# A change to a kernel

A Trainium2 kernel in raw Bass. Each change is traced through the code before it is run; then its result is given, and at the end why.

## The inputs

From the reference program:

~~~python
D_MODEL = 1024
BATCH = 1
SEQ = 256
DEPTH = 2
CHUNK = 64
QBLK = 128
EPS = 1e-6
A_HEADS = 8
A_HEAD_DIM = 64
A_WIDTH = A_HEADS * A_HEAD_DIM
A_DECAY_LORA = 64
A_AAA_LORA = 64
A_GATE_LORA = 128
A_GN_EPS = 64e-5
A_DECAY_SCALE = 0.6065306597126334
A_SHIFT_COLS = 3 * A_WIDTH + A_DECAY_LORA + A_AAA_LORA + A_GATE_LORA
A_SPLIT_POINTS = (A_WIDTH, 2 * A_WIDTH, 3 * A_WIDTH, 3 * A_WIDTH + A_DECAY_LORA,
                  3 * A_WIDTH + A_DECAY_LORA + A_AAA_LORA)
B_HEADS = 8
B_HEAD_DIM = 64
B_WIDTH = B_HEADS * B_HEAD_DIM
C_HEADS = 4
C_QK_DIM = 64
C_V_DIM = 2 * C_QK_DIM
C_QK_COLS = C_HEADS * 2 * C_QK_DIM
C_WIDTH = C_HEADS * C_V_DIM
ROPE_THETA = 500000.0
C_ROT_DIMS = C_QK_DIM // 4
N_BRANCHES = 3
D_FF = 2816
CONV_WIDTH = 3
GROUP_POINTS = (A_SHIFT_COLS,
                A_SHIFT_COLS + 3 * B_WIDTH,
                A_SHIFT_COLS + 3 * B_WIDTH + 2 * C_QK_COLS + C_WIDTH)
IN_COLS = GROUP_POINTS[2] + N_BRANCHES * D_MODEL
def setup_inputs(seed: int = 0) -> dict:
    key = jax.random.key(seed)
    ks = iter(jax.random.split(key, 40))
    nrm = lambda shape, scale: scale * jax.random.normal(next(ks), shape, jnp.float32)
    L, D = DEPTH, D_MODEL
    return {
        'x': nrm((BATCH, SEQ, D), 1.0),
        'norm_mix_g': 1.0 + nrm((L, D), 0.02),
        'norm_ffn_g': 1.0 + nrm((L, D), 0.02),
        'w_in': nrm((L, D, IN_COLS), D ** -0.5),
        'rwkv_mu': jax.random.uniform(next(ks), (L, A_SHIFT_COLS), jnp.float32),
        'rwkv_w0': nrm((L, A_WIDTH), 0.5),
        'rwkv_w_up': nrm((L, A_DECAY_LORA, A_WIDTH), 0.5 * A_DECAY_LORA ** -0.5),
        'rwkv_a0': nrm((L, A_WIDTH), 0.5),
        'rwkv_a_up': nrm((L, A_AAA_LORA, A_WIDTH), 0.5 * A_AAA_LORA ** -0.5),
        'rwkv_g_up': nrm((L, A_GATE_LORA, A_WIDTH), A_GATE_LORA ** -0.5),
        'rwkv_k_k': 0.85 + nrm((L, A_WIDTH), 0.05),
        'rwkv_k_a': 1.0 + nrm((L, A_WIDTH), 0.05),
        'rwkv_r_k': nrm((L, A_HEADS, A_HEAD_DIM), 0.1),
        'rwkv_ln_w': 1.0 + nrm((L, A_WIDTH), 0.02),
        'rwkv_ln_b': nrm((L, A_WIDTH), 0.02),
        'diff_lambda': nrm((L, 4, C_QK_DIM), 0.1),
        'diff_subln_g': 1.0 + nrm((L, C_V_DIM), 0.02),
        'w_branch_a': nrm((L, A_WIDTH, D), A_WIDTH ** -0.5),
        'w_branch_b': nrm((L, B_WIDTH, D), B_WIDTH ** -0.5),
        'w_branch_c': nrm((L, C_WIDTH, D), C_WIDTH ** -0.5),
        'w_out': nrm((L, D, D), D ** -0.5),
        'ffn_w_up': nrm((L, D, 2 * D_FF), D ** -0.5),
        'ffn_conv_w': nrm((L, CONV_WIDTH, 2 * D_FF), CONV_WIDTH ** -0.5),
        'ffn_conv_b': nrm((L, 2 * D_FF), 0.02),
        'ffn_w_down': nrm((L, D_FF, D), D_FF ** -0.5),
        'norm_final_g': 1.0 + nrm((D,), 0.02),
    }
def setup_inputs(seed=0):
    import zlib
    import numpy as np
    out = dict(_drawn_inputs(seed))
    spreads = {}
    factors = {'norm_ffn_g': 2.879,
     'rwkv_k_k': 8.0,
     'rwkv_ln_w': 7.148,
     'rwkv_ln_b': 6.401,
     'diff_lambda': 5.249,
     'diff_subln_g': 4.801,
     'ffn_conv_b': 2.954,
     'norm_final_g': 2.794}
    for name, (base, spread) in spreads.items():
        noise = np.random.default_rng([zlib.crc32(name.encode()), seed]).standard_normal(out[name].shape)
        drawn = base * np.exp(spread * noise) if base else spread * noise
        out[name] = __import__('jax').numpy.asarray(drawn.astype(out[name].dtype))
    for name, factor in factors.items():
        out[name] = (out[name] * factor).astype(out[name].dtype)
    return out
~~~

## The kernel

This version passes the check below. Parts that the changes do not touch are left out, as marked.

~~~python
from contextlib import ExitStack
import concourse.bass as bass
from concourse import mybir
F32 = mybir.dt.float32
F32R = mybir.dt.float32r
F16 = mybir.dt.float16
ALU = mybir.AluOpType
ACT = mybir.ActivationFunctionType
AX = mybir.AxisListType
P = 128
T = 256
D = 1024
KT = D // P
C = 128
HD = 64
AH = 8
CH = 4
BW = 512
BT = BW // P
FT = 2816 // P
SLAB = 1024
RING = 4
AHEAD = 3
DECAY_SCALE = 0.6065306597126334
A_SLABS = 14
LEVELS = (16, 32)
DENSE = ([("A", j) for j in range(6)]
# ... lines 28 to 35 left out
A_END = DENSE.index(("A", A_SLABS - 1)) + 1
SLABS = FFN0 + 3 * FT
FU = 4
FTURNS = (FT - 2) // FU
PLAIN_TURNS = 2
RATED_FROM = 2 + PLAIN_TURNS * FU
OUTS, OUT_OF = [], {}
# ... lines 43 to 52 left out
BANK = [0, 1, 2, 5] + [(m - 4) % 3 for m in range(4, len(OUTS) - KT)] + [5, 6, 7, 3] * 2
BEFORE = {m: max(p for p in range(m) if BANK[p] == BANK[m]) for m in range(len(OUTS)) if BANK[m] in BANK[:m]}
EMPTIED = {m: OUTS[:m + 1].count(OUTS[m]) for m in range(len(OUTS))}
WORK = [
# ... lines 57 to 67 left out
def placed(text):
    out, rest = [], list(WORK)
    for word in text.split():
        kind, _, span = word[0], word[0], word[1:]
        if kind == "+":
            for _ in range(int(span or 1)):
                out.append(rest.pop(0))
        else:
            first, _, last = span.partition("-")
            out += [(kind, n) for n in range(int(first), int(last or first) + 1)]
    return out + rest
STEPS = placed(
# ... lines 80 to 83 left out
ACT_STEPS = placed(
# ... lines 85 to 90 left out
DVE_STEPS = placed(
# ... lines 92 to 98 left out
TIMES = {}
ORD = {}
# ... lines 101 to 103 left out
X_STEP = {s: i for i, s in enumerate(s for s in STEPS if s[0] == "dxy" and s[2] < LEVELS[-1])}
X_STEPS = len(X_STEP)
CF = {"ident": (0, 128), "ones": (128, 128), "pad0": (256, 128), "cos": (384, 256), "sin": (640, 256),
      "rowL": (896, 128), "rowR": (1024, 64), "eps": (1088, 1), "gneps": (1089, 1), "kkb": (1090, 1), "kkm": (1098, 1), "kke": (1099, 1),
      "zero": (1091, 1), "quart": (1092, 4)}
NCF = 1100
BASE = 16
CB = {"maskS": (0, 128), "mask64": (128, 128), "skip": (256, 384), "eye64": (640, 64)}
CB.update({f"level{z}": (704 + 64 * i, 64) for i, z in enumerate(LEVELS)})
NCB = 704 + 64 * len(LEVELS)
# ... lines 114 to 118 left out
NPM = _o + _o % 2
UPS = PM["wa_up"][0]
X_PART = [slice(0, 2), slice(2, 4), slice(4, 8)]
HALF = [slice(0, SLAB // 2), slice(SLAB // 2, SLAB)]
NPF = 8 + 8 * FT
ACT_OWN = {"turn": 0, "layer": 16}
DVE_OWN = {"turn": 8, "layer": 124}
class Own:
    def __init__(self, eng, sem, counts):
        self.eng, self.sem, self.counts = eng, sem, counts
        self.base, self.n = 0, 0
    def mark(self, ins):
        ins.then_inc(self.sem, 1)
        self.n += 1
        return self.n
    def wait(self, n=None):
        self.eng.wait_ge(self.sem, self.base + (self.n if n is None else n))
def hybrid_blocks(nc, x_t, w_in, mix_in, ffn_in, fin_in, cf_in, cb_in, y_out):
    DEPTH = w_in.shape[0] // SLABS
    with ExitStack() as ctx:
        def sb(name, shape, dt=F32):
            return ctx.enter_context(nc.sbuf_tensor("sb_" + name, shape, dt))
        def sem(name):
            return ctx.enter_context(nc.semaphore(name))
        raw = sb("raw", [P, RING, SLAB])
        hi = sb("hi", [P, RING, SLAB], F32R)
        lo = sb("lo", [P, RING, SLAB], F32R)
# ... lines 146 to 149 left out
        oh, ol = o2[:, 0, :, :], o2[:, 1, :, :]
# ... lines 151 to 166 left out
        rs = sb("rs", [P, T + 2])
        def cst(name):
            a, n = CF[name]
            return cf[:, a:a + n]
        def unit(i, n=1):
            return rw[:, i * 1024:(i + n) * 1024]
        def tiles(i, n=1):
            return unit(i, n).rearrange("p (c t) -> p c t", t=T)
        R, K, V, KKt, A_, SG = [tiles(i) for i in (0, 1, 2, 4, 5, 6)]
        AR = unit(8, 2).rearrange("p (c h a t) -> p c h a t", c=BT, h=2, a=2)
        SQ, SB = tiles(8), tiles(9)
        PP = rw[:, 10240:10240 + 8 * (C + 1)].rearrange("p (n t) -> p n t", t=C + 1)
        DD, DG = rw[:, 10240:10496], rw[:, 10496:10752]
# ... lines 180 to 182 left out
        KV = unit(6).rearrange("p (q h c n) -> p q h c n", q=2, h=2, c=BT)
        NU = unit(5).rearrange("p (q c h n) -> p q c h n", q=4, c=2, h=2)
        OT = KKt
        GATE_UNIT = (1, 2, 5, 0, 3, 4)
        HF = unit(0, 2).rearrange("p (c t) -> p c t", t=T)
        XSQ = unit(2, 2).rearrange("p (c t) -> p c t", t=T)
        MG = unit(6, 2).rearrange("p (c t) -> p c t", t=T)
        BTMP = unit(8, 2).rearrange("p (b s c t) -> p b s c t", b=2, s=2, t=T)
        TMP = qb[:, 0:2, :]
        RATED = o2[:, :, BT:, :]
        XR = unit(4, 2).rearrange("p (k t) -> p k t", t=T)
        GF = unit(4)
        YT = unit(0, 2).rearrange("p (b n) -> p b n", b=4)
        UM = unit(8).rearrange("p (s t) -> p s t", s=4)
        CV = unit(9).rearrange("p (s t) -> p s t", s=4)
        ABT = inv[:, 0:2048].rearrange("p (c i n) -> p c i n", c=BT, i=4)
        KBT = inv[:, 2048:4096].rearrange("p (c i n) -> p c i n", c=BT, i=4)
        X = inv[:, 4096:5120].rearrange("p (c i n) -> p c i n", c=BT, i=4)
        Y = inv[:, 5120:6144].rearrange("p (c i n) -> p c i n", c=BT, i=4)
        M1 = unit(1).rearrange("p (c i n) -> p c i n", c=BT, i=4)
        BLK = [slice(HD * b, HD * (b + 1)) for b in range(2)]
        OTHER = BLK[::-1]
        HEAD_SUMS = ([(slice(0, P), slice(0, P), slice(0, 512), 0)]
                     + [(to, at, slice(512, 1024), 1) for to, at in zip(BLK, OTHER)])
        QUART = cst("quart")
        BIN, BTMP16 = inv[:, 6144:6400], inv[:, 4096:4224]
        BX, BA = inv[:, 5632:6144], inv[:, 5120:5632]
        BXT = BA
        BOUT = [unit(2)[:, a:a + 512].rearrange("p (n d k) -> p n d k", d=2, k=16) for a in (0, 512)]
        STAY = AB = [inv[:, a:a + 768].rearrange("p (h n) -> p h n", h=2) for a in (0, 4352)]
        LEFT = [inv[:, a:a + 768] for a in (768, 5120)]
        TAKE = [inv[:, 1536:2304], unit(10)[:, 0:768]]
        PARTNER = [tiles(8), tiles(9)]
        PC = inv[:, 2304:3328].rearrange("p (s m n) -> p s m n", s=2, m=2)
        ATC = inv[:, 3328:4352].rearrange("p (s k t) -> p s k t", s=2, k=2)
        OC = inv[:, 4352:5376].rearrange("p (c t) -> p c t", c=CH)
        OSQ = inv[:, 5376:6400].rearrange("p (c t) -> p c t", c=CH)
        psum = ctx.enter_context(nc.psum_tensor("psum", [P, 8, 512], F32))
        bank = [psum[:, i, :] for i in range(8)]
        def banks(b, n=2):
            return psum[:, b:b + n, :]
        def mask(name):
            a, n = CB[name]
            return cb[:, a:a + n]
        def par(name, i=0, n=1):
            a = PM[name][0]
            return pm[:, a + i:a + i + n]
        raw_in = [sem(f"raw_in{i}") for i in range(RING)]
        hi_done = sem("hi_done")
        lo_done = sem("lo_done")
        slab_done = sem("slab_done")
# ... lines 234 to 237 left out
        first_hi, first_lo = sem("first_half_hi"), sem("first_half_lo")
        down_done = sem("down_done")
        zeros_set, zeros_used = sem("zeros_set"), sem("zeros_used")
        ups_in_s = sem("low_rank_in")
        mix_in_s, ffn_in_s = sem("mix_params_in"), sem("ffn_params_in")
        square_done = sem("square_done")
        squared = sem("squared")
        rms_inv = sem("rms_inv")
        split_h, split_l = sem("split_h"), sem("split_l")
        merged_h, merged_l = sem("merged_h"), sem("merged_l")
        x_ready = sem("x_ready")
        mixed_now = sem("mixed_now")
        mixed = sem("mixed")
        partner_in = [sem("query_partners_in"), sem("key_partners_in")]
        gates_ready = sem("gates_ready")
        merged_b, merged = sem("merged_b"), sem("merged")
        y_ready, y_stored = sem("y_ready"), sem("y_stored")
        square_sum = sem("square_sum")
        up_scaled, low_out = sem("up_scaled"), sem("low_out")
        rated_x, rated_h, rated_l = sem("rated_x"), sem("rated_h"), sem("rated_l")
        tap2, conv_done = sem("tap2"), sem("conv_done")
        silu_done, prod_done, prod_h, prod_l = sem("silu_done"), sem("prod_done"), sem("prod_h"), sem("prod_l")
        pe_ = {k: sem("pe_" + k) for k in TIMES
               if k not in ("D", "E", "xs", "gsig", "prepa", "prepb", "rk", "kkn", "kkq", "lora", "gn3", "gn4", "rope",
                            "sel", "sol", "back", "place", "ov")}
        act_ = {k: sem("act_" + k) for k in TIMES
                if k not in ("D", "E", "xs", "norm", "prepa", "prepb", "bon", "mat", "m1", "dxy", "s", "as", "ov",
                             "rope", "gsig", "blk", "sol")}
        dve_ = {k: sem("dve_" + k) for k in TIMES
                if k not in ("D", "E", "xs", "norm", "lora", "up", "kkq", "kk", "natv", "natk", "u", "ov", "o", "gsig",
                             "ct", "cav", "blk")}
        dve_mid = {k: sem("dve_mid_" + k) for k in ("lam", "prepb", "bon", "cs", "crms", "place")}
        act_mid = {k: sem("act_mid_" + k) for k in ("up", "crms")}
        x_done = sem("x_done")
        diagonal_done = sem("first_half_of_inverse_done")
        ones_set = sem("ones_set")
        rates_decayed = sem("rates_decayed")
        act_own_s, dve_own_s = sem("act_own"), sem("dve_own")
        block = ctx.enter_context(nc.Block())
        def n_of(kind, l, k):
            return l * TIMES[kind] + k
        def n_out(l, m):
            return emptied[OUTS[m]], l * OUTS.count(OUTS[m]) + EMPTIED[m]
        OUT_BV, OUT_CV = OUT_OF[DENSE.index(("Bv", 3))][1], OUT_OF[DENSE.index(("Cv", 3))][1]
        OUT_BK, OUT_CQ, OUT_CK, OUT_O = (OUT_OF[DENSE.index(k)][0] for k in (("Bk", 3), ("Cq", 3), ("Ck", 3), ("O", 0)))
        def ahead_in(split, l, i, n):
            split(None, (n + AHEAD) % RING, l * SLABS + 3 * FU * i + n,
                  l * (16 * SLABS // RING) + (16 * 3 * FU // RING) * i + 16 * ((n + AHEAD) // RING + 1))
        def tap(col, k):
            return pf[:, bass.ds(col + k, 1)]
        def gate(g, c, n=1):
            i = GATE_UNIT[2 * g + c // BT]
            return tiles(i)[:, c % BT:c % BT + n, :]
        def on_diagonal(v):
            src = banks(4).rearrange("p h (k n) -> p (h k) n", n=HD)[:, :, BASE * v:BASE * (v + 1)]
            return BIN.rearrange("p (k q) -> p k q", k=16), src
        def nat(c, b):
            return BLK[b ^ (c & 1)]
        def nat_rows(q):
            return q // 2, q % 2
        def a_tile(j):
            if j < 2:
                return (DD, DG)[j][:, :]
            return (K, R, V)[(j - 2) // BT][:, (j - 2) % BT, :]
        @block.sync
        def _(sp):
            sp.dma_start(raw[:, 0, HALF[0]], w_in[0, :, HALF[0]]).then_inc(first_in, 16)
            sp.dma_start(pm[:, 0:UPS], mix_in[0, :, 0:UPS]).then_inc(mix_in_s, 16)
            sp.dma_start(raw[:, 0, HALF[1]], w_in[0, :, HALF[1]]).then_inc(raw_in[0], 16)
            sp.dma_start(x[:, X_PART[2], :], x_t[:, X_PART[2], :]).then_inc(x_in[2], 16)
            for s in (1, 2):
                sp.dma_start(raw[:, s], w_in[s]).then_inc(raw_in[s], 16)
            sp.dma_start(cf[:, :], cf_in).then_inc(const_in, 16)
            sp.dma_start(raw[:, 3], w_in[3]).then_inc(raw_in[3], 16)
            sp.dma_start(cb[:, :], cb_in).then_inc(const_in, 16)
            sp.dma_start(pm[:, UPS:], mix_in[0, :, UPS:]).then_inc(ups_in_s, 16)
            with sp.Fori(1, DEPTH * SLABS // RING + 1) as i:
                for s in range(RING):
                    sp.wait_ge(hi_done, RING * i + (s - RING + 1))
                    sp.wait_ge(lo_done, RING * i + (s - RING + 1))
                    sp.dma_start(raw[:, s], w_in[RING * i + s]).then_inc(raw_in[s], 16)
            for b in range(4):
                sp.wait_ge(y_ready, b + 1)
                sp.dma_start(y_out[b // 2, :, 512 * (b % 2):512 * (b % 2) + 512], YT[:, b, :]).then_inc(y_stored, 16)
            sp.wait_ge(y_stored, 64)
            sp.wait_ge(ups_in_s, 16 * DEPTH + 16)
            sp.wait_ge(mix_in_s, 16 * DEPTH + 16)
            sp.wait_ge(ffn_in_s, 16 * DEPTH + 16)
            for s in range(RING):
                sp.wait_ge(raw_in[s], 16 * (DEPTH * SLABS // RING + 1))
        @block.gpsimd
        def _(pool):
            pool.wait_ge(split_l, KT)
            pool.dma_start(pf[:, :], ffn_in[0]).then_inc(ffn_in_s, 16)
            for l in range(DEPTH):
                pool.wait_ge(act_["kk"], n_of("kk", l, 1))
                pool.memset(BX, 0.0).then_inc(ones_set, 1)
                pool.wait_ge(ones_set, 3 * l + 1)
                for a in range(2):
                    pool.memset(BX[:, BASE * a:BASE * a + 33 * (BASE - 1) + 1:33], 1.0).then_inc(ones_set, 1)
                pool.wait_ge(act_["o"], n_of("o", l, 1))
                for i in range(2):
                    pool.wait_ge(*n_out(l, (OUT_CQ, OUT_CK)[i]))
                    for m in range(2):
                        for b in range(2):
                            to, of = HD * m + 8 * b, HD * m + 8 * (1 - b)
                            pool.dma_start(PARTNER[i][to:to + 8], (qc, kc)[i][of:of + 8, :, :])\
                                .then_inc(partner_in[i], 16)
                if l == DEPTH - 1:
                    pool.wait_ge(rated_l, 2 * DEPTH)
                    pool.dma_start(GF[:, :], fin_in).then_inc(fin_loaded, 16)
                pool.wait_ge(conv_done, l * 2 * FT + 2 * FT)
                pool.dma_start(pf[:, :], ffn_in[l + 1]).then_inc(ffn_in_s, 16)
        @block.tensor
        def _(pe):
            def mm(out, lhsT, rhs, start, stop):
                return pe.matmul(out, lhsT, rhs, start=start, stop=stop, skip_group_check=True)
            def after(sig, kind, l, k):
                if k:
                    pe.wait_ge(sig[kind], n_of(kind, l, k))
            def split_mm(out, w, a, start, stop):
                mm(out, w[0], a[0], start, False)
                mm(out, w[0], a[1], False, False)
                return mm(out, w[1], a[0], False, stop)
            def dense(l, n):
                s, kind = n % RING, DENSE[n][0]
                pe.wait_ge(lo_done, l * SLABS + n + 1)
                for m in OUT_OF[n]:
                    if m in BEFORE and m not in OUT_OF[n - 1]:
# ... lines 367 to 386 left out
                else:
                    m = OUT_OF[n][0]
                    src = (oh, ol) if kind == "O" else (hh, hl)
                    for k in range(KT):
                        cols = slice(k * P, (k + 1) * P)
                        last = split_mm(bank[BANK[m]][:, 0:T], (hi[:, s, cols], lo[:, s, cols]),
                                        (src[0][:, k, :], src[1][:, k, :]), k == 0, k == KT - 1)
                last.then_inc(slab_done, 1)
            def two_slabs(slab, s0_, tiles):
                pe.wait_ge(lo_done, slab + 2)
                for k in range(KT):
                    pe.wait_ge(split_l, tiles + k + 1)
                    for i in range(2):
                        s, cols = (s0_ + i) % RING, slice(k * P, (k + 1) * P)
                        last = split_mm(bank[i][:, 0:T], (hi[:, s, cols], lo[:, s, cols]),
                                        (hh[:, k, :], hl[:, k, :]), k == 0, k == KT - 1)
                        if k == KT - 1:
                            last.then_inc(slab_done, 1)
            def two_of_output(l, n):
                for i in range(2):
                    pe.wait_ge(lo_done, l * SLABS + n + i + 1)
                    m = OUT_OF[n + i][0]
                    if m in BEFORE:
                        pe.wait_ge(*n_out(l, BEFORE[m]))
                for part in (range(0, 6), range(6, KT)):
                    for i in range(2):
# ... lines 413 to 419 left out
                        if part[-1] == KT - 1:
                            last.then_inc(slab_done, 1)
            def first_slab():
                pe.wait_ge(first_lo, 1)
                for k in range(KT):
                    if k == KT // 2:
                        pe.wait_ge(lo_done, 1)
                    pe.wait_ge(split_l, k + 1)
                    cols = slice(k * P, (k + 1) * P)
                    last = split_mm(bank[0][:, 0:T], (hi[:, 0, cols], lo[:, 0, cols]), (hh[:, k, :], hl[:, k, :]),
                                    k == 0, k == KT - 1)
                last.then_inc(slab_done, 1)
            def head_sums(b0, src):
                for b in range(2):
                    for rows, to in zip(BLK, OTHER if b else BLK):
                        last = mm(bank[b0 + b][to, :], cst("ones")[rows, 0:HD], src[rows, b * 512:(b + 1) * 512], True,
                                  True)
                return last
            def norm(n):
                pe.wait_ge(squared, n + 1)
                last = mm(bank[4][:, 0:T], cst("ones"), XSQ[:, 0, :], True, n % 2 == 1)
                if n % 2 == 0:
                    for tok in range(2):
                        last = mm(bank[4][:, T + tok:T + tok + 1], XSQ[:, 0, tok * P:(tok + 1) * P],
                                  cst("ones")[:, 0:1], False, True)
                last.then_inc(pe_["norm"], 1)
# ... lines 446 to 734 left out
            def ffn_up(l, t, n):
                if t == RATED_FROM:
                    pe.wait_ge(rated_l, 2 * l + 2)
                for which in range(2):
                    s, out = (n + which) % RING, bank[2 * (t % 2) + which]
                    pe.wait_ge(lo_done, l * SLABS + n + which + 1)
                    if t > 1:
                        pe.wait_ge(up_scaled, l * 2 * FT + 2 * t + which - 3)
                    tiles_k = [(k, slice(k * P, (k + 1) * P)) for k in range(KT)]
                    if t >= RATED_FROM:
                        for k, cols in tiles_k:
                            mm(out[:, :], hi[:, s, cols], RATED[:, :, k, :], k == 0, False)
                        for k, cols in tiles_k:
                            last = mm(out[:, 0:T], lo[:, s, cols], RATED[:, 0, k, :], False, k == KT - 1)
                    else:
                        for k, cols in tiles_k:
                            last = split_mm(out[:, 0:T], (hi[:, s, cols], lo[:, s, cols]), (hh[:, k, :], hl[:, k, :]),
                                            k == 0, k == KT - 1)
                    last.then_inc(slab_done, 1)
            def ffn_down(l, t, n):
                slab, s, last = l * SLABS + n, n % RING, t == FT - 1
                pe.wait_ge(lo_done, slab + 1)
                pe.wait_ge(prod_l, l * FT + t + 1)
                if l == DEPTH - 1:
                    if t == 0:
                        for tok in range(2):
                            for k in range(KT):
                                mm(bank[4 + 2 * tok + k // 4][:, k % 4 * P:(k % 4 + 1) * P],
                                   x[:, k, tok * P:(tok + 1) * P], cst("ident"), k % 4 == 0, False)
                    for b in range(4):
                        tok, cols = slice(b // 2 * P, (b // 2 + 1) * P), slice(b % 2 * 512, (b % 2 + 1) * 512)
                        out = split_mm(bank[4 + b][:, :], (oh[:, t % 4, tok], ol[:, t % 4, tok]),
                                       (hi[:, s, cols], lo[:, s, cols]), False, last)
                        if b == 3:
                            out.then_inc(slab_done, 1)
                        elif last:
                            out.then_inc(down_done, 1)
                    return
                for c in range(KT):
                    cols = slice(c * P, (c + 1) * P)
                    out = split_mm(bank[4 + c // 2][:, (c % 2) * T:(c % 2 + 1) * T], (hi[:, s, cols], lo[:, s, cols]),
                                   (oh[:, t % 4, :], ol[:, t % 4, :]), t == 0 and c % 2 == 0, False)
                    if c == KT - 1:
                        out.then_inc(slab_done, 1)
                    elif last and c % 2:
                        out.then_inc(down_done, 1)
            pe.wait_ge(zeros_set, 1)
            for n in range(5):
                last = mm(bank[7][:, 0:T], XSQ[:, 0, 0:P], XSQ[:, 0, :], n == 0, n == 4)
            last.then_inc(zeros_used, 1)
            for l in range(DEPTH):
                pe.wait_ge(mix_in_s, 16 * l + 16)
                for s in STEPS:
                    step(l, s)
                two_slabs(l * SLABS + FFN0, FFN0 % RING, l * 2 * KT + KT)
                norm(2 * l + 1)
                ffn_up(l, 1, FFN0 + 2)
                for t in range(2, FT, 2):
                    n = FFN0 + 3 * t - 2
                    ffn_up(l, t, n)
                    ffn_up(l, t + 1, n + 2)
                    ffn_down(l, t - 2, n + 4)
                    ffn_down(l, t - 1, n + 5)
                ffn_down(l, FT - 2, SLABS - 2)
                ffn_down(l, FT - 1, SLABS - 1)
        @block.scalar
        def _(act):
            own = Own(act, act_own_s, ACT_OWN)
            def load_parameters(l):
                act.dma_start(pm[:, 0:UPS], mix_in[l, :, 0:UPS]).then_inc(mix_in_s, 16)
                act.dma_start(pm[:, UPS:], mix_in[l, :, UPS:]).then_inc(ups_in_s, 16)
            def do(out, in_, func, scale=1.0, bias=0.0, **kw):
                return act.activation(out, in_, func, scale=scale, bias=bias, **kw)
            def split(m, s, used, landed):
                act.wait_ge(raw_in[s], landed)
                if used is not None:
                    act.wait_ge(slab_done, used)
                do(hi[:, s, :], raw[:, s, :], ACT.Copy).then_inc(hi_done, 1)
            def ahead(l, n):
                split(n + AHEAD, (n + AHEAD) % RING, l * SLABS + n if n else None,
                      l * (16 * SLABS // RING) + 16 * ((n + AHEAD) // RING + 1))
            def hi_merged(l, cp):
                pair = slice(2 * cp, 2 * cp + 2)
                act.wait_ge(merged, l * (KT // 2) + cp + 1)
                do(oh[:, pair, :], MG[:, pair, :], ACT.Copy).then_inc(merged_h, 1)
            def empty(l, n):
                kind = DENSE[n][0]
# ... lines 822 to 828 left out
                elif kind in ("Bv", "Cv"):
                    act.wait_ge(slab_done, l * SLABS + n + 1)
                    for tt, m in enumerate(OUT_OF[n]):
                        do((vb if kind == "Bv" else vc)[:, tt, :], bank[BANK[m]][:, :], ACT.Copy,
                           scale=rs[:, T + tt:T + tt + 1]).then_inc(emptied["act"], 1)
                elif kind == "BR" and DENSE[n][1] == 2:
                    cp = DENSE[n][2]
# ... lines 836 to 839 left out
                elif kind == "O":
# ... lines 841 to 843 left out
                    act.wait_ge(*n_out(l, OUT_O + c))
                    do(hh[:, c, :], x[:, c, :], ACT.Copy, scale=pf[:, c:c + 1]).then_inc(split_h, 1)
                    if c % 2:
                        do(XSQ[:, c - 1:c + 1, :], x[:, c - 1:c + 1, :], ACT.Square).then_inc(square_done, 1)
            def square(b):
                do(XSQ[:, 2 * b:2 * b + 2, :], x[:, 2 * b:2 * b + 2, :], ACT.Square).then_inc(square_done, 1)
            def norm(n, b=4, w=T + 2):
                act.wait_ge(pe_["norm"], n + 1)
                own.mark(do(rs[:, 0:w], bank[b][:, 0:w], ACT.Ln, scale=1.0 / D, bias=cst("eps")))
                own.wait()
                do(rs[:, 0:w], rs[:, 0:w], ACT.Exp, scale=-0.5).then_inc(rms_inv, 1)
            def natural(to, src):
                to, src = [t.rearrange("p (k par n) -> p k par n", k=2, par=2) for t in (to, src)]
                do(to[:, :, 0, :], src[:, :, 0, :], ACT.Copy)
                for b, o in zip(BLK, OTHER):
                    ins = do(to[o, :, 1, :], src[b, :, 1, :], ACT.Copy)
                return ins
            def step(l, s):
# ... lines 862 to 868 left out
                elif kind == "xs":
                    if c == 0:
                        for b in range(4):
# ... lines 872 to 878 left out
                            for t in (2 * b, 2 * b + 1):
                                do(hh[:, t, :], x[:, t, :], ACT.Copy, scale=par("g", t)).then_inc(split_h, 1)
                            if l and b:
                                square(b - 1)
# ... lines 883 to 911 left out
                elif kind == "upg":
# ... lines 913 to 920 left out
                    own.wait()
                    do(PP, PP, ACT.Exp, scale=-DECAY_SCALE).then_inc(act_["upg"], 1)
                elif kind == "kkq":
                    act.wait_ge(mixed, l * A_SLABS + 6)
# ... lines 925 to 935 left out
                elif kind == "kkn":
                    own.wait()
                    own.mark(do(unit(9), unit(9), ACT.Ln, scale=float(2 ** 20), bias=cst("kke")))
                    own.wait()
                    do(unit(9), unit(9), ACT.Exp, scale=-0.5, bias=cst("kkb")).then_inc(act_["kkn"], 1)
                elif kind == "rk":
                    act.wait_ge(dve_mid["prepb"], n_of("prepb", l, 1))
# ... lines 943 to 950 left out
                elif kind == "sel":
                    act.wait_ge(pe_["blk"], n_of("blk", l, 1))
                    do(on_diagonal(0)[0], on_diagonal(0)[1], ACT.Copy, scale=QUART[:, 0:1]).then_inc(act_["sel"], 1)
                elif kind == "back":
                    act.wait_ge(dve_["sol"], n_of("sol", l, 5))
# ... lines 956 to 988 left out
                elif kind == "kv":
                    act.wait_ge(pe_["kv"], n_of("kv", l, 1))
                    do(KV.rearrange("p q h (k par) n -> p (q h) k par n", par=2)[:, :, :, 0, :],
                       bank[3].rearrange("p (a k n) -> p a k n", a=4, k=2), ACT.Copy).then_inc(act_["kv"], 1)
                elif kind == "u":
                    act.wait_ge(pe_["u"], n_of("u", l, c + 1))
# ... lines 995 to 1008 left out
                elif kind == "gn2":
# ... lines 1010 to 1013 left out
                    own.wait()
                    do(unit(6), unit(6), ACT.Exp, scale=-0.5).then_inc(act_["gn2"], 1)
                    act.preload_act_table_set("sigmoid_and_others")
                elif kind == "gn3":
# ... lines 1018 to 1021 left out
                elif kind == "gn4":
                    act.wait_ge(dve_["gn3"], n_of("gn3", l, 1))
                    do(oh[:, 0:BT, :], OT, ACT.Copy).then_inc(act_["gn4"], 1)
                elif kind == "bz":
                    act.wait_ge(pe_["bz"], n_of("bz", l, c + 1))
# ... lines 1027 to 1029 left out
                elif kind == "btri":
                    act.wait_ge(pe_["btri"], n_of("btri", l, c + 1))
                    do(AB[j][:, :, P:T], bank[4 + 2 * j][:, 0:T].rearrange("p (h n) -> p h n", h=2), ACT.Copy).then_inc(act_["btri"], 1)
                elif kind == "bav":
                    act.wait_ge(pe_["bav"], n_of("bav", l, c + 1))
                    do(oh[:, BT + c, :], bank[7][:, 0:T], ACT.Copy).then_inc(act_["bav"], 1)
                elif kind == "cs":
                    n, keys = ORD[s], P * (s[2] + 1)
# ... lines 1038 to 1044 left out
                elif kind == "ct":
                    act.wait_ge(pe_["ct"], n_of("ct", l, c + 1))
                    do(ATC[:, c % 2, 0, :], bank[7][:, 0:T], ACT.Copy)
                    do(ATC[:, c % 2, 1, P:T], bank[7][:, T:T + P], ACT.Copy).then_inc(act_["ct"], 1)
                elif kind == "cav":
                    act.wait_ge(pe_["cav"], n_of("cav", l, c + 1))
                    do(OC[:, c, :], bank[7][:, 0:T], ACT.Copy)
                    do(OSQ[:, c, :], bank[7][:, 0:T], ACT.Square).then_inc(act_["cav"], 1)
                elif kind == "crms":
# ... lines 1054 to 1057 left out
                    own.wait()
                    do(OSQ[:, :, :], OSQ[:, :, :], ACT.Exp, scale=-0.5).then_inc(act_mid["crms"], 1)
                    act.wait_ge(dve_mid["crms"], n_of("crms", l, 1))
                    do(oh[:, 2 * BT:3 * BT, :], OC[:, :, :], ACT.Copy).then_inc(act_["crms"], 1)
                elif kind == "gsig":
                    act.wait_ge(*n_out(l, OUT_OF[DENSE.index(("G", KT * min(c, 2) + KT - 1))][0]))
# ... lines 1064 to 1072 left out
            def conv(l, t, u, which, col, reuse):
                act.wait_ge(up_scaled, l * 2 * FT + 2 * t + (which + 1))
                if reuse:
                    act.wait_ge(prod_l, l * FT + t + (-1))
                k = 2 * (u % 2) + which
                do(CV[:, k, :], UM[:, k, :], ACT.Identity, scale=tap(col, 2), bias=tap(col, 3)).then_inc(tap2, 1)
            def low_half(l, i, u, which):
                act.wait_ge(slab_done, l * SLABS + 3 * FU * i + (FFN0 + 3 * (u - u % 2) - 1 + 2 * (u % 2) + which))
                k = 2 * (u % 2) + which
                do(UM[:, k, :], bank[k][:, T:2 * T], ACT.Copy).then_inc(low_out, 1)
            def rated_hi(l, b):
                four = slice(4 * b, 4 * b + 4)
                act.wait_ge(rated_x, 2 * l + b + 1)
                do(RATED[:, 0, four, :], XR[:, four, :], ACT.Copy).then_inc(rated_h, 1)
            def silu(l, t, u):
                act.wait_ge(conv_done, l * 2 * FT + 2 * t + 1)
                g = CV[:, 2 * (u % 2), :]
                do(g, g, ACT.Silu).then_inc(silu_done, 1)
            def product(l, t, u):
                act.wait_ge(prod_done, l * FT + t + 1)
                do(oh[:, u % 4, :], CV[:, 2 * (u % 2), :], ACT.Copy).then_inc(prod_h, 1)
            def first_hi_of(half):
                act.wait_ge(raw_in[0] if half else first_in, 16)
                do(hi[:, 0, HALF[half]], raw[:, 0, HALF[half]], ACT.Copy).then_inc(hi_done if half else first_hi, 1)
                if half == 0:
                    act.wait_ge(mix_in_s, 16)
# ... lines 1099 to 1143 left out
                if l + 1 < DEPTH:
                    ahead(l, SLABS - 2)
                act.preload_act_table_set("natural_log_exp_and_others")
                assert own.n == ACT_OWN["layer"], ("act", own.n)
            own.base, own.n = DEPTH * ACT_OWN["layer"], 0
            for b in range(4):
                if b < 3:
                    act.wait_ge(down_done, 3 * DEPTH - 3 + b + 1)
                else:
                    act.wait_ge(slab_done, DEPTH * SLABS)
                do(XSQ[:, 2 * (b % 2):2 * (b % 2) + 2, :].rearrange("p c t -> p (c t)"), bank[4 + b][:, :], ACT.Square,
                   accum_out=rs[:, b:b + 1]).then_inc(square_done, 1)
                if b % 2:
                    r = rs[:, 4 + b // 2:5 + b // 2]
                    act.wait_ge(square_sum, b // 2 + 1)
                    own.mark(do(r, r, ACT.Ln, scale=1.0 / D, bias=cst("eps")))
                    own.wait()
                    do(r, r, ACT.Exp, scale=-0.5).then_inc(rms_inv, 1)
        @block.vector
        def _(dve):
            own = Own(dve, dve_own_s, DVE_OWN)
            tt = dve.tensor_tensor
            stt = dve.scalar_tensor_tensor
            def bc(ap, n, w):
                return ap.unsqueeze(2).broadcast_to([P, n, w])
            def rep(ap, n):
                return ap.unsqueeze(1).broadcast_to([P, n, ap.shape[1]])
            def rep_on(ap, n):
                return ap.unsqueeze(1).broadcast_to([ap.shape[0], n, ap.shape[1]])
            def quads(ap):
                return ap.rearrange("p (i n) -> p i n", i=4)
            def split(m, s, used, landed):
                if used is not None:
                    dve.wait_ge(slab_done, used)
                dve.wait_ge(hi_done, m + 1)
                tt(lo[:, s, :], raw[:, s, :], hi[:, s, :].bitcast(F32), ALU.subtract).then_inc(lo_done, 1)
            def ahead(l, n):
                split(l * SLABS + (n + AHEAD), (n + AHEAD) % RING, l * SLABS + n if n else None, None)
            def lo_x(l, half, t):
                dve.wait_ge(split_h, l * 2 * KT + KT * half + t + 1)
                stt(hl[:, t, :], x[:, t, :], pf[:, t:t + 1] if half else par("g", t),
                    hh[:, t, :].bitcast(F32), ALU.mult, ALU.subtract).then_inc(split_l, 1)
            def add_squares(n):
                dve.wait_ge(square_done, 4 * n + 4)
                own.mark(tt(XSQ[:, 0:4, :], XSQ[:, 0:4, :], XSQ[:, 4:8, :], ALU.add))
                own.wait()
                own.mark(tt(XSQ[:, 0:2, :], XSQ[:, 0:2, :], XSQ[:, 2:4, :], ALU.add))
                own.wait()
                tt(XSQ[:, 0, :], XSQ[:, 0, :], XSQ[:, 1, :], ALU.add).then_inc(squared, 1)
            def lo_merged(l, cp):
                pair = slice(2 * cp, 2 * cp + 2)
                dve.wait_ge(merged_h, l * (KT // 2) + cp + 1)
                tt(ol[:, pair, :], MG[:, pair, :], oh[:, pair, :].bitcast(F32), ALU.subtract).then_inc(merged_l, 1)
            def mix_before(l, j):
                dst = a_tile(j)
                dve.wait_ge(mixed_now, l * A_SLABS + j + 1)
                stt(dst[:, 1:T], TMP[:, j % 2, 0:T - 1], par("mu", j), dst[:, 1:T], ALU.mult, ALU.add)\
                    .then_inc(mixed, 1)
            def rotate(l, i):
                q = (qc, kc)[i]
                dve.wait_ge(partner_in[i], 64 * l + 64)
                own.mark(tt(PARTNER[i], PARTNER[i], rep(cst("sin"), BT), ALU.mult))
                own.mark(tt(q[:, :, :], q[:, :, :], rep(cst("cos"), BT), ALU.mult))
                own.wait()
                tt(q[:, :, :], q[:, :, :], PARTNER[i], ALU.add).then_inc(dve_["rope"], 1)
            def empty(l, n):
# ... lines 1210 to 1212 left out
                if kind not in ("Bv", "Cv"):
                    dve.wait_ge(slab_done, l * SLABS + n + 1)
                if kind == "A":
                    j = DENSE[n][1]
                    if j == 0:
                        dve.wait_ge(rms_inv, 2 * l + 1)
                    if j >= 2:
                        dve.wait_ge(mixed, l * A_SLABS + j - 1)
                    tt(TMP[:, j % 2, :], b[:, 0:T], rs[:, 0:T], ALU.mult).then_inc(emptied["dve"], 1)
                    if j:
                        mix_before(l, j - 1)
                elif kind in ("Bq", "Bk"):
                    if n == A_END:
                        dve.wait_ge(mixed, l * A_SLABS + A_SLABS)
                    stt((qb if kind == "Bq" else kb)[:, DENSE[n][1], :], b[:, 0:T],
                        HD ** -0.5 if kind == "Bq" else 1.0, rs[:, 0:T], ALU.mult, ALU.mult).then_inc(emptied["dve"], 1)
                elif kind in ("Cq", "Ck"):
                    tt((qc if kind == "Cq" else kc)[:, DENSE[n][1], :], b[:, 0:T], rs[:, 0:T], ALU.mult)\
                        .then_inc(emptied["dve"], 1)
                elif kind == "G":
                    g, c = divmod(DENSE[n][1], KT)
                    tt(gate(g, c)[:, 0, :], b[:, 0:T], rs[:, 0:T], ALU.mult).then_inc(emptied["dve"], 1)
                elif kind == "BR":
                    g, cp = DENSE[n][1:]
# ... lines 1237 to 1262 left out
            def step(l, s):
# ... lines 1264 to 1460 left out
                elif kind == "gn4":
                    dve.wait_ge(act_["gn4"], n_of("gn4", l, 1))
                    tt(ol[:, 0:BT, :], OT, oh[:, 0:BT, :].bitcast(F32), ALU.subtract).then_inc(dve_["gn4"], 1)
                elif kind == "bz":
                    dve.wait_ge(act_["bz"], n_of("bz", l, c + 1))
# ... lines 1466 to 1480 left out
                elif kind == "cs":
# ... lines 1482 to 1497 left out
                    own.wait()
                    stt(a, b, small[:, f + 8:f + 9], a, ALU.mult, ALU.add).then_inc(dve_["cs"], 1)
                elif kind == "rope":
                    rotate(l, c)
# ... lines 1502 to 1509 left out
            def scale_up(l, t, u, which, slab):
                k = 2 * (u % 2) + which
                dve.wait_ge(slab_done, slab + 1)
                tt(UM[:, k, :], bank[k][:, 0:T], rs[:, 0:T], ALU.mult).then_inc(up_scaled, 1)
            def add_up(l, t, u, which):
                k = 2 * (u % 2) + which
                dve.wait_ge(low_out, l * 2 * (FT - RATED_FROM) + 2 * t + (which + 1 - 2 * RATED_FROM))
                tt(UM[:, k, :], UM[:, k, :], bank[k][:, 0:T], ALU.add).then_inc(up_scaled, 1)
            def rate(k):
                ins = stt(XR[:, k, :], x[:, k, :], pf[:, k:k + 1], rs[:, 0:T], ALU.mult, ALU.mult)
                if k % 4 == 3:
                    ins.then_inc(rated_x, 1)
            def rated_lo(l, b):
                four = slice(4 * b, 4 * b + 4)
                dve.wait_ge(rated_h, 2 * l + b + 1)
                tt(RATED[:, 1, four, :], XR[:, four, :], RATED[:, 0, four, :].bitcast(F32), ALU.subtract)\
                    .then_inc(rated_l, 1)
            def conv(l, t, u, which, col):
                k = 2 * (u % 2) + which
                dve.wait_ge(tap2, l * 2 * FT + 2 * t + (which + 1))
                own.mark(stt(CV[:, k, 1:T], UM[:, k, 0:T - 1], tap(col, 1), CV[:, k, 1:T], ALU.mult, ALU.add))
                own.wait()
                stt(CV[:, k, 2:T], UM[:, k, 0:T - 2], tap(col, 0), CV[:, k, 2:T], ALU.mult, ALU.add)\
                    .then_inc(conv_done, 1)
            def product(l, t, u):
                g, v = CV[:, 2 * (u % 2), :], CV[:, 2 * (u % 2) + 1, :]
                dve.wait_ge(silu_done, l * FT + t + 1)
                dve.wait_ge(conv_done, l * 2 * FT + 2 * t + 2)
                tt(g, g, v, ALU.mult).then_inc(prod_done, 1)
            def product_lo(l, t, u):
                dve.wait_ge(prod_h, l * FT + t + 1)
                tt(ol[:, u % 4, :], CV[:, 2 * (u % 2), :], oh[:, u % 4, :].bitcast(F32), ALU.subtract)\
                    .then_inc(prod_l, 1)
            def first_lo_of(half):
                cols = HALF[half]
                dve.wait_ge(hi_done if half else first_hi, 1)
                tt(lo[:, 0, cols], raw[:, 0, cols], hi[:, 0, cols].bitcast(F32), ALU.subtract)\
                    .then_inc(lo_done if half else first_lo, 1)
            def add_down(l, b):
                if b < 3:
                    dve.wait_ge(down_done, 3 * l + b + 1)
                else:
                    dve.wait_ge(slab_done, l * SLABS + SLABS)
                pair = x[:, 2 * b:2 * b + 2, :].rearrange("p c t -> p (c t)")
                tt(pair, pair, bank[4 + b][:, :], ALU.add).then_inc(x_ready, 1)
            dve.memset(XSQ[:, 0, :], 0.0).then_inc(zeros_set, 1)
            for l in range(DEPTH):
# ... lines 1557 to 1562 left out
                ahead(l, FFN0 + 1)
                dve.wait_ge(rms_inv, 2 * l + 2)
                for t in range(2):
                    for which in range(2):
# ... lines 1567 to 1575 left out
                    def take(n):
                        ahead_in(lambda m, s, used, landed: split(used + AHEAD, s, used, None), l, i, n)
                    def up(t, u, which, slab):
                        if rated:
                            add_up(l, t, u, which)
                        else:
                            scale_up(l, t, u, which, slab)
# ... lines 1583 to 1603 left out
                def piece(i, u, r):
                    if i == 0:
                        first = 3 * (u // 2 - 1)
                        for k in ((first,), (first + 1, first + 2))[r]:
                            rate(k)
                    elif u == 2 and r == 0:
                        rated_lo(l, 0)
                    elif u == 2:
                        rate(6)
                        rate(7)
                    elif r == 1:
                        rated_lo(l, 1)
                turn(0, False)
                turn(1, False)
                with dve.Fori(PLAIN_TURNS, FTURNS) as i:
                    turn(i, True)
                assert own.n - before == DVE_OWN["turn"], ("dve turn", own.n - before)
                own.base, own.n = l * DVE_OWN["layer"], before + FTURNS * DVE_OWN["turn"]
                if l + 1 < DEPTH:
                    ahead(l, SLABS - 2)
                assert own.n == DVE_OWN["layer"], ("dve", own.n)
            own.base, own.n = DEPTH * DVE_OWN["layer"], 0
            dve.wait_ge(fin_loaded, 16)
            for i in range(2):
                dve.wait_ge(square_done, 8 * DEPTH + 2 * i + 2)
                tt(rs[:, 4 + i:5 + i], rs[:, 2 * i:2 * i + 1], rs[:, 2 * i + 1:2 * i + 2], ALU.add).then_inc(square_sum, 1)
                dve.wait_ge(rms_inv, 2 * DEPTH + i + 1)
                for b in (2 * i, 2 * i + 1):
                    stt(YT[:, b, :], bank[4 + b][:, :], rs[:, 4 + i:5 + i], GF[:, b % 2 * 512:(b % 2 + 1) * 512],
                        ALU.mult, ALU.mult).then_inc(y_ready, 1)
        return nc
def constants():
    import numpy as np
    cf, cb = np.zeros((P, NCF), np.float32), np.zeros((P, NCB), np.float32)
    def put(dst, where, name, a):
        dst[:a.shape[0], where[name][0]:where[name][0] + where[name][1]] = a
    i = np.arange(P)
    row, col = i[:, None], i[None, :]
    put(cf, CF, "ident", np.eye(P))
    put(cf, CF, "ones", np.ones((P, P)))
    half = HD // 8
    inv_freq = np.float32(500000.0) ** (-np.arange(0, 2 * half, 2, dtype=np.float32) / np.float32(2 * half))
    ang = inv_freq[:, None].astype(np.float32) * np.arange(T, dtype=np.float32)[None, :]
    cos, sin = np.ones((P, T)), np.zeros((P, T))
    for m in range(2):
        for o in (0, half):
            cos[m * HD + o:m * HD + o + half] = np.cos(ang)
            sin[m * HD + o:m * HD + o + half] = np.sin(ang) if o else -np.sin(ang)
    put(cf, CF, "cos", cos)
    put(cf, CF, "sin", sin)
    put(cf, CF, "rowL", np.broadcast_to((i < 64).astype(np.float32)[None, :], (P, P)))
    put(cf, CF, "rowR", np.full((P, 64), -1e30 / HD))
    for name, v in (("eps", 1e-6), ("gneps", 64e-5), ("kkb", 10 * np.log(2.0)), ("kkm", -1e-24),
                    ("kke", 2.0 ** 20 * 1e-24)):
        put(cf, CF, name, np.full((P, 1), v))
    put(cf, CF, "quart", row // BASE % 4 == np.arange(4)[None, :])
    put(cb, CB, "maskS", row < col)
    put(cb, CB, "mask64", np.concatenate([row % HD < col[:, 0:HD], row % HD <= col[:, 0:HD]], axis=1))
    put(cb, CB, "skip", np.concatenate([row <= col, np.zeros((P, P)), row <= col], axis=1))
    def level(t, s, z):
        return (t // (2 * z) == s // (2 * z)) & (t // z % 2 == 1) & (s // z % 2 == 0)
    row, col = row % HD, col[:, 0:HD]
    eye = (row == col).astype(np.float32)
    put(cb, CB, "eye64", eye)
    for z in LEVELS:
        put(cb, CB, f"level{z}", eye - level(row, col, z))
    return cf, cb.astype(np.float16)
def lay_out(a):
    import numpy as np
    L = a["w_in"].shape[0]
    f = {k: np.asarray(v) for k, v in a.items()}
    def cols_major(w, cols):
        n, k, m = w.shape
        return w.reshape(n, k // P, P, m // cols, cols).transpose(0, 3, 2, 1, 4)
# ... lines 1678 to 1680 left out
    def square(x):
        return cols_major(x, P).reshape(L, -1, P, SLAB)
    def values(x):
        return x.reshape(L, 4, 2, P, BW).transpose(0, 1, 3, 2, 4).reshape(L, 4, P, SLAB)
# ... lines 1685 to 1707 left out
    def vec(x):
        return x.reshape(L, -1, P).transpose(0, 2, 1)
# ... lines 1710 to 1729 left out
_INS = ["x_t", "w_stream", "mix_par", "ffn_par", "final_g", "const_f", "const_b"]
def kernel(**inputs):
# ... lines 1732 to 1736 left out
    args = [nc.dram_tensor(n, arrays[n].shape, mybir.dt.from_np(arrays[n].dtype), kind="ExternalInput").ap()
            for n in _INS]
    y = nc.dram_tensor("y_t", (2, P, D), F32, kind="ExternalOutput").ap()
# ... lines 1740 to 1744 left out
~~~

## The check

Each version is built for the chip and then run in the instruction-level simulator with its race detector on. The run must end, and the outputs must be finite and agree with the reference within bounds. A version can fail by a data race, a semaphore race, a deadlock, NaN or inf, wrong values, a read of memory that it has not written, or a refusal by the build. The simulator fills memory that was never written with NaN and refuses most reads of bytes that still belong to an earlier tile.

## Change 1, to the kernel above

~~~diff
--- before.py
+++ after.py
@@ -253,6 +253,7 @@
         merged_b, merged = sem("merged_b"), sem("merged")
         y_ready, y_stored = sem("y_ready"), sem("y_stored")
         square_sum = sem("square_sum")
+        y_weighted, y_last = sem("y_weighted"), sem("y_last")
         up_scaled, low_out = sem("up_scaled"), sem("low_out")
         rated_x, rated_h, rated_l = sem("rated_x"), sem("rated_h"), sem("rated_l")
         tap2, conv_done = sem("tap2"), sem("conv_done")
@@ -316,7 +317,7 @@
                     sp.wait_ge(hi_done, RING * i + (s - RING + 1))
                     sp.wait_ge(lo_done, RING * i + (s - RING + 1))
                     sp.dma_start(raw[:, s], w_in[RING * i + s]).then_inc(raw_in[s], 16)
-            for b in range(4):
+            for b in range(3):
                 sp.wait_ge(y_ready, b + 1)
                 sp.dma_start(y_out[b // 2, :, 512 * (b % 2):512 * (b % 2) + 512], YT[:, b, :]).then_inc(y_stored, 16)
             sp.wait_ge(y_stored, 64)
@@ -751,6 +752,22 @@
                             last = split_mm(out[:, 0:T], (hi[:, s, cols], lo[:, s, cols]), (hh[:, k, :], hl[:, k, :]),
                                             k == 0, k == KT - 1)
                     last.then_inc(slab_done, 1)
+            def last_down(l):
+                for tok in range(2):
+                    for t in (FT - 2, FT - 1):
+                        s = (SLABS - FT + t) % RING
+                        if tok == 0:
+                            pe.wait_ge(lo_done, l * SLABS + SLABS - FT + t + 1)
+                            pe.wait_ge(prod_l, l * FT + t + 1)
+                        of = slice(tok * P, (tok + 1) * P)
+                        for b in (2 * tok, 2 * tok + 1):
+                            cols = slice(b % 2 * 512, (b % 2 + 1) * 512)
+                            out = split_mm(bank[4 + b][:, :], (oh[:, t % 4, of], ol[:, t % 4, of]),
+                                           (hi[:, s, cols], lo[:, s, cols]), False, t == FT - 1)
+                            if b == 3:
+                                out.then_inc(slab_done, 1)
+                            elif t == FT - 1:
+                                out.then_inc(down_done, 1)
             def ffn_down(l, t, n):
                 slab, s, last = l * SLABS + n, n % RING, t == FT - 1
                 pe.wait_ge(lo_done, slab + 1)
@@ -767,8 +784,6 @@
                                        (hi[:, s, cols], lo[:, s, cols]), False, last)
                         if b == 3:
                             out.then_inc(slab_done, 1)
-                        elif last:
-                            out.then_inc(down_done, 1)
                     return
                 for c in range(KT):
                     cols = slice(c * P, (c + 1) * P)
@@ -795,8 +810,11 @@
                     ffn_up(l, t + 1, n + 2)
                     ffn_down(l, t - 2, n + 4)
                     ffn_down(l, t - 1, n + 5)
-                ffn_down(l, FT - 2, SLABS - 2)
-                ffn_down(l, FT - 1, SLABS - 1)
+                if l == DEPTH - 1:
+                    last_down(l)
+                else:
+                    ffn_down(l, FT - 2, SLABS - 2)
+                    ffn_down(l, FT - 1, SLABS - 1)
         @block.scalar
         def _(act):
             own = Own(act, act_own_s, ACT_OWN)
@@ -1159,6 +1177,11 @@
                     own.mark(do(r, r, ACT.Ln, scale=1.0 / D, bias=cst("eps")))
                     own.wait()
                     do(r, r, ACT.Exp, scale=-0.5).then_inc(rms_inv, 1)
+            act.wait_ge(rms_inv, 2 * DEPTH + 2)
+            act.wait_ge(y_weighted, 2)
+            do(YT[:, 3, :], YT[:, 3, :], ACT.Copy, scale=rs[:, 5:6]).then_inc(y_last, 1)
+            act.wait_ge(y_last, 1)
+            act.dma_start(y_out[1, :, 512:1024], YT[:, 3, :]).then_inc(y_stored, 16)
         @block.vector
         def _(dve):
             own = Own(dve, dve_own_s, DVE_OWN)
@@ -1624,12 +1647,23 @@
                 assert own.n == DVE_OWN["layer"], ("dve", own.n)
             own.base, own.n = DEPTH * DVE_OWN["layer"], 0
             dve.wait_ge(fin_loaded, 16)
+            def weighted(b):
+                dve.wait_ge(square_done, 8 * DEPTH + b + 1)
+                tt(YT[:, b, :], bank[4 + b][:, :], GF[:, (b - 2) * 512:(b - 1) * 512], ALU.mult).then_inc(y_weighted, 1)
             for i in range(2):
+                if i:
+                    weighted(2)
                 dve.wait_ge(square_done, 8 * DEPTH + 2 * i + 2)
                 tt(rs[:, 4 + i:5 + i], rs[:, 2 * i:2 * i + 1], rs[:, 2 * i + 1:2 * i + 2], ALU.add).then_inc(square_sum, 1)
+                if i:
+                    weighted(3)
                 dve.wait_ge(rms_inv, 2 * DEPTH + i + 1)
-                for b in (2 * i, 2 * i + 1):
-                    stt(YT[:, b, :], bank[4 + b][:, :], rs[:, 4 + i:5 + i], GF[:, b % 2 * 512:(b % 2 + 1) * 512],
+                if i:
+                    dve.wait_ge(y_weighted, 1)
+                    dve.tensor_scalar(YT[:, 2, :], YT[:, 2, :], rs[:, 5:6], None, ALU.mult).then_inc(y_ready, 1)
+                    continue
+                for b in range(2):
+                    stt(YT[:, b, :], bank[4 + b][:, :], rs[:, 4:5], GF[:, b * 512:(b + 1) * 512],
                         ALU.mult, ALU.mult).then_inc(y_ready, 1)
         return nc
 def constants():
~~~

### Trace

1. Hunks in order.
- New semaphores `y_weighted`, `y_last`.
- Sync: the store loop runs `range(3)`; `y_stored` is still awaited at 64.
- Tensor: new `last_down(l)`, writing banks 4 to 7 from `oh`, `ol`, `hi`, `lo`; it waits on `lo_done`, `prod_l` and raises `slab_done`, `down_done`.
- `ffn_down`: the `down_done` increment of the last-layer branch is removed.
- Main tensor loop: the last layer calls `last_down` in place of two `ffn_down` calls.
- Scalar: scales `YT[:, 3, :]` by `rs[:, 5:6]` in place, then stores it by DMA.
- Vector: `weighted(2)`, `weighted(3)` read banks 6, 7 and `GF`; `YT[:, 2, :]` is scaled in place.

2. Indices of `last_down`. FT = 2816 // 128 = 22. For t = 20, `SLABS - FT + t` = SLABS − 2; for t = 21, SLABS − 1. These are the `n` of the replaced calls, so `s = n % RING` is unchanged. The `lo_done` waits are l·SLABS + SLABS − 1 and l·SLABS + SLABS, equal to the old `slab + 1`. The `prod_l` waits are 22 + 21 = 43 and 44. `t % 4` gives 0 and 1; `of` matches the old `tok` for b // 2. All operands are those of the old code.

3. Matmul order. tok 0: t=20 into banks 4, 5; t=21 into banks 4, 5 with stop. tok 1: t=20 into banks 6, 7; t=21 into banks 6, 7 with stop. All `start` flags are False; the only `start` on these banks came at t == 0 with `k % 4 == 0`. Each bank receives both terms in the old order, so the sums are the same. Both waits for both t are passed during tok 0, before any tok 1 matmul on the same queue.

4. Counts. `down_done`: layer 0 gives 3 (c = 1, 3, 5). In `last_down`, b=0 at t=21 gives 4, b=1 gives 5, b=2 at t=21 gives 6. The scalar waits `3 * DEPTH - 3 + b + 1` are 4, 5, 6, each met by the final write of bank 4 + b. `slab_done`: b == 3 fires at t=20 (2·SLABS − 1) and t=21 (2·SLABS), two increments as before. The removed `elif last` branch was only reachable at t=21 of the last layer, which no longer goes through `ffn_down`.

5. Is the later `slab_done` = 2·SLABS − 1 needed to produce `lo_done` 2·SLABS or `prod_l` 44? That value now arrives only after both waits, so such a need would be a cycle. `split` for slab n + AHEAD waits on `slab_done` l·SLABS + n; slab SLABS − 1 has n = SLABS − 4, so it needs 2·SLABS − 4, raised before `last_down`. `prod_l` 44 chains through `prod_h`, `prod_done`, `silu_done`, `conv_done`, `tap2`, `up_scaled`, `low_out`. `low_half` waits on up slabs: for t=20, n = FFN0 + 58, up slabs end at FFN0 + 61, count FFN0 + 62 = SLABS − 4. `ahead(l, SLABS - 2)` waits only l·SLABS + SLABS − 2 and is skipped for the last layer by `if l + 1 < DEPTH`. The body of `turn` is left out; the printed waits show no value of 2·SLABS − 1. The sync loop's last trips wait for `hi_done`, `lo_done` up to 2·SLABS, which do not depend on it.

6. Are slots overwritten while tok 1 still reads them? Slots of slabs SLABS − 2 and SLABS − 1 in `hi`, `lo` would be rewritten by a split of slab SLABS + 2 or later, which waits on `slab_done` 2·SLABS − 1 at least, raised by the last reader of slab SLABS − 2. `oh[:, 0]` and `oh[:, 1]` get no product after t=21. No writer remains.

7. PSUM bank conflicts. The Trainium skill, "PSUM — Partial Sum Buffer", states that any two engines on one bank and quadrant at once collide, reads included, and that matmuls complete in program order. Scalar squares bank 4 after `down_done` 4 while the tensor engine writes banks 5, 6, 7; bank 5 after 5 while it writes 6, 7; bank 6 after 6; bank 7 after `slab_done` 2·SLABS. Vector reads banks 4, 5 after `square_done` 18. `weighted(2)` waits `8 * DEPTH + 3` = 19, the Square of bank 6; `weighted(3)` waits 20, the Square of bank 7. The base 16 agrees with the kept wait `8 * DEPTH + 2 * i + 2` = 18, 20. While vector reads bank 6, scalar reads bank 7 and never returns to 6.

8. Writes to `YT[:, 2:4]` are now not behind `rms_inv` 6. `YT` is units 0–1; block 2, 3 is unit 1. Scalar's Squares write `XSQ` (units 2–3), `GF` is unit 4, `UM`, `CV` are units 8, 9: disjoint. Unit 1 also holds `K`, `M1` and a gate, all of the mixing phase. The old writes to `YT[:, 0:2]` touch unit 0 only, so they do not cover this; the cover is `square_done` 19, which follows `down_done` 6, a tensor completion behind the whole layer-1 feed-forward, itself behind the mixing output through `split_l`. `GF` is covered by `dve.wait_ge(fin_loaded, 16)`; columns (b − 2)·512 give 0:512 and 512:1024, as `b % 2` did.

9. In-place scaling of block 2. The Trainium skill, "VectorE: DVE Perf Modes", warns that a same-engine read after write needs a semaphore. `dve.wait_ge(y_weighted, 1)` covers `weighted(2)`. Can another increment meet it? Both increments come from the one vector queue, which is strict FIFO, so 1 belongs to block 2. `rs[:, 5:6]` is final after Exp, `rms_inv` 2·DEPTH + 1 + 1 = 6, waited just before. The output coincides exactly with the input, not partially. One SBUF tensor and one SBUF fp32 pointer scalar, both from partition 0, are legal. `weighted` has one PSUM input only.

10. Block 3 on scalar. `act.wait_ge(rms_inv, 6)` orders the Copy behind its own Exp; `y_weighted` 2 orders it behind `weighted(3)`. The scale is a [128, 1] SBUF pointer on a Copy, which the activation accepts as a per-partition operand. Vector reads `rs[:, 5:6]` concurrently, read against read. `y_last` sits on the Copy itself, and the DMA is issued after `wait_ge(y_last, 1)`. Scalar is a legal HWDGE issuer, fp32 to fp32.

11. Deadlock in the tail. Vector: `weighted(2)` needs 19; scalar reaches b=2 after `square_sum` 1, raised at i=0. Then 20, `square_sum` 2, `weighted(3)`, `rms_inv` 6. Scalar needs `square_sum` 2 and `y_weighted` 2, both issued before vector's `rms_inv` 6 wait. No cycle forms.

12. Stores. `y_ready` now reaches 3: blocks 0, 1, then 2, all from vector in order. `y_stored` gets 3 × 16 from sync and 16 from scalar; the only wait is the full 64, which needs all four. `y_out[1, :, 512:1024]` is block 3's old target. The product order changes from (psum·rs)·g to (psum·g)·rs, a rounding difference only.

13. Semaphores grow by two: roughly 45 named plus three families of at most some 40 kinds stay under the 256 on the core, of which some are reserved (the figure is given in the Trainium skill, "Trainium Architecture — The Big Picture"); `TIMES` is left out, so the total cannot be formed exactly.

14. No fault was found. The riskiest new access is `weighted(2)` reading bank 6 early, closed by `dve.wait_ge(square_done, 8 * DEPTH + b + 1)`. Residual risks are a cycle through the unprinted `turn` and the two-queue increments of `y_stored`. The forecast is a pass.

Verdict before the run: it passes the check (chance of passing: 88 in 100).

### Result

The version passed the check. It also gave the right result on a Trainium2 chip.

## Why change 1 passed

A near version failed with a data race:

~~~text
PsumBankConflict: PSUM bank conflict (core 0): Activation READ(psum) and the earlier DVE READ(psum) both use PSUM bank 6, partitions 0-31, and nothing orders them: the earlier instruction is DVE instruction #1281 and engine Activation is only synchronized with DVE instructions through #1278.
Prior Instruction I-13586 : DVE TensorTensor wait:S[down_done]>=6 out=[dt.float32@sb_rw_set+1024:[[11272, 128], [1, 512]]] in=[dt.float32@psum_set+3072:[[4096, 128], [1, 512]], dt.float32@sb_rw_set+4096:[[11272, 128], [1, 512]]] op=AluOpType.mult  update:S[y_weighted]++1
[cut]
~~~

From that version to this one:

~~~diff
--- before.py
+++ after.py
@@ -1648,12 +1648,14 @@
             own.base, own.n = DEPTH * DVE_OWN["layer"], 0
             dve.wait_ge(fin_loaded, 16)
+            def weighted(b):
+                dve.wait_ge(square_done, 8 * DEPTH + b + 1)
+                tt(YT[:, b, :], bank[4 + b][:, :], GF[:, (b - 2) * 512:(b - 1) * 512], ALU.mult).then_inc(y_weighted, 1)
             for i in range(2):
                 if i:
-                    for b in (2, 3):
-                        dve.wait_ge(*((down_done, 3 * DEPTH) if b == 2 else (slab_done, DEPTH * SLABS)))
-                        tt(YT[:, b, :], bank[4 + b][:, :], GF[:, (b - 2) * 512:(b - 1) * 512], ALU.mult)\
-                            .then_inc(y_weighted, 1)
+                    weighted(2)
                 dve.wait_ge(square_done, 8 * DEPTH + 2 * i + 2)
                 tt(rs[:, 4 + i:5 + i], rs[:, 2 * i:2 * i + 1], rs[:, 2 * i + 1:2 * i + 2], ALU.add).then_inc(square_sum, 1)
+                if i:
+                    weighted(3)
                 dve.wait_ge(rms_inv, 2 * DEPTH + i + 1)
                 if i:
~~~

The fragile place is bank 6 in the tail, read by both scalar and vector. The Trainium skill, "PSUM — Partial Sum Buffer", states the rule: two engines on one bank and quadrant at once collide, reads against reads included. The message applies the same rule.

The near version guarded the vector multiply of bank 6 with `(down_done, 3 * DEPTH)`; the message shows it as I-13586, `wait:S[down_done]>=6`. Scalar's Square of `bank[4 + b]` at b = 2 waits on `3 * DEPTH - 3 + b + 1` = 6, so one increment released both readers. The message names only an Activation read; it is this Square, scalar's one printed tail read of bank 6.

Here `weighted` opens with `dve.wait_ge(square_done, 8 * DEPTH + b + 1)`: 19 for bank 6, 20 for bank 7, each raised on that bank's Square. Bank 7 had the same shared release on `slab_done` in the near version (the part of the message shown names only bank 6). `weighted(3)` also stands after the wait at `8 * DEPTH + 2 * i + 2` = 20. In the original kernel that wait, 18 and 20, protected the `stt` reads of all four banks.

The trace in hindsight. Step 7 decided it: it applied the bank rule to read against read and matched 19 and 20 to the Squares of banks 6 and 7; step 14 named the same wait. One count in it is false: step 13's "roughly 45 named" is low, since the printed `sem` calls outside the three families already make 60 (`raw_in` as 4, `partner_in` as 2, `dve_mid` and `act_mid` as 8) and lines 234 to 237 are left out; with three families of 40 the 60 make 180, still under the 256 on the core, of which some are reserved. Step 5 rested on the left-out `turn`, step 8 on unprinted mixing lines for the earlier uses of unit 1, step 6 partly on the unprinted split calls, and step 13 on a guess at `TIMES`. The run settles the cycle through `turn`, the semaphore total, and the increments of `y_stored` from two queues under the single wait at 64.

To carry over. When a change moves a vector read of a PSUM bank earlier and scalar also reads that bank and quadrant, check that one reader waits for the other's completion, not only for the matmul's. A semaphore value that releases both readers leaves them unordered.
